# A change to a kernel

A Trainium2 kernel in raw Bass. Each change is traced through the code before it is run; then its result is given, and at the end why.

## The inputs

From the reference program:

~~~python
D_MODEL = 2048
BATCH = 1
SEQ = 512
DEPTH = 1
DEC_BATCH = 8
DEC_SEQ = 16
PAST_LEN = 128
CHUNK = 64
SSM_WIDTH = D_MODEL // 2
SSM_GROUP = 16
SSM_GROUPS = SSM_WIDTH // SSM_GROUP
SSM_STATE = 64
HEAD_DIM = 64
N_HEADS = (D_MODEL // 2) // HEAD_DIM
N_KV_HEADS = max(1, N_HEADS // 8)
GQA_GROUP = N_HEADS // N_KV_HEADS
ATTN_WIDTH = N_HEADS * HEAD_DIM
KV_WIDTH = N_KV_HEADS * HEAD_DIM
WINDOW = 128
BAND_CHUNKS = -(-WINDOW // CHUNK)
SCALE = HEAD_DIM ** -0.5
N_BUCKETS = 32
MAX_DISTANCE = 128
EPS = 1e-6
IN_WIDTH = 2 * SSM_WIDTH + 2 * ATTN_WIDTH + 2 * KV_WIDTH + 2 * D_MODEL
SPLITS = (SSM_WIDTH,
          2 * SSM_WIDTH,
          2 * SSM_WIDTH + ATTN_WIDTH,
          2 * SSM_WIDTH + ATTN_WIDTH + KV_WIDTH,
          2 * SSM_WIDTH + ATTN_WIDTH + 2 * KV_WIDTH,
          2 * SSM_WIDTH + 2 * ATTN_WIDTH + 2 * KV_WIDTH,
          2 * SSM_WIDTH + 2 * ATTN_WIDTH + 2 * KV_WIDTH + D_MODEL)
kernel_name = "hybrid_s5_swa_sink_stream_step"
~~~

The reference program's inputs, by name, type and shape:

~~~text
x_prompt: float32 [1, 512, 2048]
x_sample: float32 [8, 16, 2048]
cache_k: float32 [1, 8, 128, 2, 64]
cache_v: float32 [1, 8, 128, 2, 64]
state_ssm_re: float32 [1, 8, 64, 64]
state_ssm_im: float32 [1, 8, 64, 64]
norm_gain: float32 [1, 2048]
w_in: float32 [1, 2048, 8448]
ssm_a_re: float32 [1, 64, 64]
ssm_a_im: float32 [1, 64, 64]
ssm_log_dt: float32 [1, 64]
ssm_b_re: float32 [1, 64, 64, 16]
ssm_b_im: float32 [1, 64, 64, 16]
ssm_c_re: float32 [1, 64, 16, 64]
ssm_c_im: float32 [1, 64, 16, 64]
ssm_d: float32 [1, 1024]
w_glu: float32 [1, 1024, 1024]
b_glu: float32 [1, 1024]
q_gain: float32 [1, 64]
k_gain: float32 [1, 64]
attn_sinks: float32 [1, 16]
rel_bias: float32 [32, 16]
w_out_a: float32 [1, 1024, 2048]
w_out_b: float32 [1, 1024, 2048]
w_o: float32 [1, 2048, 2048]
~~~

## The kernel

This version passes the check below. Parts that the changes do not touch are left out, as marked.

~~~python
from contextlib import ExitStack
import concourse.bass as bass
from concourse import mybir
F32 = mybir.dt.float32
F32R = mybir.dt.float32r
ALU = mybir.AluOpType
ACT = mybir.ActivationFunctionType
AX = mybir.AxisListType
ds = bass.ds
P = 128
D = 2048
KT = D // P
PROMPT, SB, ST = 512, 8, 16
TOK = PROMPT + SB * ST
HALF = TOK // 2
W = 1024
HT = W // P
GROUPS, CH, NS = 64, 16, 64
PAIRS = GROUPS // 2
STEP = 8
NCH = TOK // STEP
PCH = PROMPT // STEP
BLK = 8
HD, QC, BAND, PAD = 64, 64, 192, 128
SKEYS = PAD + ST
# ... lines 26 to 28 left out
RELW = 256
MASK = -1e30
N_UNITS = 102
U_K, U_V, U_Q, U_Z, U_G, U_GLU, U_OUT, U_WO = 8, 9, 10, 18, 34, 66, 70, 86
# ... lines 33 to 37 left out
class Steps:
    def __init__(self, eng, sem):
        self.eng, self.sem, self.base, self.n = eng, sem, 0, 0
# ... lines 41 to 43 left out
    def wait(self):
        self.eng.wait_ge(self.sem, self.base + self.n)
    def loop(self, i, per):
        self.start = self.base + self.n
        self.base, self.n, self.per = self.start + i * per, 0, per
    def end(self, count):
        assert self.n == self.per, (self.n, self.per)
        self.base, self.n = self.start + self.per * count, 0
def build(nc, xT, gain, wts, cst, onehot, rel_tab, sinks, sinks_s, a_re, a_im, log_dt, b_re, b_im, c_re, c_im,
# ... lines 53 to 57 left out
    u_scr = dram("u_scr", (HT, P, TOK))
# ... lines 59 to 61 left out
    f_scr = dram("f_scr", (16, QC, RELW))
    b_scr = dram("b_scr", (P, PAIRS, 2, P))
    c_scr = dram("c_scr", (P, PAIRS, 2, P))
# ... lines 65 to 69 left out
    def at(name, off, shape, dt=F32):
        return nc.alloc_sbuf_tensor_at(name, shape, dt, offset=SBUF0 + 4 * off)
    X, M, R, T, E, S = 0, 20480, 30720, 43008, 48128, 50688
# ... lines 73 to 79 left out
    mixed = at("mixed", X, [P, KT, TOK])
    mix_hi = at("mix_hi", X + 10240, [P, KT, TOK], F32R)
    mix_lo = at("mix_lo", M, [P, KT, TOK], F32R)
    brb_hi = at("brb_hi", M, [P, HT, TOK], F32R)
# ... lines 84 to 89 stand in the diff
    dI = at("dI", M + 7680, [32, BLK, CH])
    bdiag = at("bdiag", M + 7808, [P, BLK, 2, 2 * CH])
    pt1 = at("pt1", M + 8320, [P, BLK, 2, 2, CH])
    pt2 = at("pt2", M + 8832, [P, BLK, 2, 2, CH])
    U = at("U", M, [P, GROUPS, NCH])
    Bst = [at(f"Bst{i}", M + 5120 + 2048 * i, [P, BLK, 2, P]) for i in range(2)]
# ... lines 96 to 114 left out
    raw = [at(f"raw{i}", R + 2048 * i, [P, D]) for i in range(2)]
    w_hi = [at(f"w_hi{i}", R + 4096 + 4096 * i, [P, D], F32R) for i in range(2)]
    w_lo = [at(f"w_lo{i}", R + 6144 + 4096 * i, [P, D], F32R) for i in range(2)]
    sq = [at(f"sq{i}", T + 640 * i, [P, TOK]) for i in range(2)]
    ssum = at("ssum", T + 1280, [P, TOK])
    sp = {n: at(f"sp_{n}", T + 1920 + 32 * i, [P, PAIRS]) for i, n in enumerate(
        "are aim dt arg mag ang t k ks r rc rs sn cs den lr li nr cr ci x1 x2 p2r p2i p4r p4i y1 y2".split())}
    bre = at("bre", T + 2816, [P, PAIRS, CH])
    bim = at("bim", T + 3328, [P, PAIRS, CH])
    cre = at("cre", T + 3840, [P, PAIRS, CH])
    cim = at("cim", T + 4352, [P, PAIRS, CH])
    hot = at("hot", T + 4864, [32, RELW])
    V = at("V", T, [P, PAIRS, 2, NCH])
# ... lines 128 to 136 left out
    Eb = [at(f"E{i}", E + 640 * i, [P, TOK]) for i in range(4)]
    rinv = at("rinv", S, [P, TOK])
    Qp = at("Qp", S + 640, [HD + 1, 8, QC])
    Hst = at("Hst", S + 1152, [P, 4, 2, NCH])
    ident = at("ident", S + 1792, [P, P])
    bones = at("bones", S + 1920, [P, P])
# ... lines 143 to 150 left out
    bcol = small("bcol", [P, HT])
    qgc = small("qgc", [P, 1])
    kgc = small("kgc", [P, 1])
    sk = small("sk", [P, 8])
    nsk = small("nsk", [P, 8])
    skS = small("skS", [P, 2])
# ... lines 157 to 164 left out
    dsk = small("dsk", [32, PAIRS])
    tab = small("tab", [32, 16])
    diag = small("diag", [32, CH])
    mask_row = at("mask_row", E + 1280, [1, KVW])
    zeros = at("zeros", E + 2056, [P, P])
    fsb = at("fsb", E + 2184, [16, RELW])
    ones = at("ones", E, [P, P])
    vN = at("vN", E, [P, 5, P])
    with ctx:
        def sem(name):
            return ctx.enter_context(nc.semaphore(name))
        ps = ctx.enter_context(nc.psum_tensor("ps", [P, 8, 512], F32))
        x_loaded = [sem(f"x_loaded{k}") for k in range(KT)]
        small_loaded = sem("small_loaded")
# ... lines 179 to 185 stand in the diff
        rel_ready, rel_copied = sem("rel_ready"), sem("rel_copied")
        f_stored = sem("f_stored")
        dve_step, act_step = sem("dve_step"), sem("act_step")
        prep = sem("prep")
        par_dve, par_act = sem("par_dve"), sem("par_act")
# ... lines 191 to 197 stand in the diff
        v_trans, v_copied = sem("v_trans"), sem("v_copied")
# ... lines 199 to 205 stand in the diff
        bias_loaded, m_zeroed = sem("bias_loaded"), sem("m_zeroed")
        zb_loaded, o_loaded = [sem(f"zb_loaded{i}") for i in range(3)], [sem(f"o_loaded{i}") for i in range(2)]
        y_loaded, h_staged, y_done = sem("y_loaded"), sem("h_staged"), sem("y_done")
# ... lines 209 to 222 left out
        kvo_stored = sem("kvo_stored")
        def acc(p):
# ... lines 225 to 230 stand in the diff
            return [t[:, k, :] for t in parts for k in range(t.shape[1])]
        x_tiles = tiles(x_hi), tiles(x_lo)
        g_tiles = tiles(g_hi), tiles(g_lo)
        bra_tiles = tiles(bra_hi), tiles(bra_lo)
# ... lines 235 to 250 stand in the diff
        @block.gpsimd
        def _(pool):
            for k, (part, value) in enumerate(((ones[:], 1.0), (zeros[:], 0.0),
                                               (mask_row[:, PAD:KVW], 0.0), (mask_row[:, 0:PAD], MASK),
                                               (Qp[HD:HD + 1], 1.0))):
# ... lines 256 to 317 stand in the diff
                    for ri in range(2):
                        last = nc.tensor.matmul(ps[0:32, 4 + j // 4, (j % 4) * P:(j % 4 + 1) * P],
                                                bdiag[:, j, ri, :], powers[:, j, 0, ri, 0:P],
                                                start=(ri == 0), stop=(ri == 1))
                last.then_inc(kk_ready, 1)
                for half in range(2):
                    if half:
                        pe.wait_ge(kk_copied, i + 1)
                    for j in range(4):
                        for ri in range(2):
                            s = 2 * j + ri
# ... lines 329 to 344 stand in the diff
            for j in range(5):
# ... lines 346 to 359 stand in the diff
            pe.wait_ge(normed, 9)
            for b in range(8):
# ... lines 362 to 368 stand in the diff
                            col = (2 * (j % 2) + ri) * NCH
                            last = nc.tensor.matmul(ps[64 * g2:64 * g2 + 64, 4 + 2 * (b % 2) + j // 2, col:col + NCH],
                                                    Bst[b // 2 % 2][:, 4 * (b % 2) + j, ri, 64 * g2:64 * g2 + 64],
                                                    U[:, 2 * (4 * b + j) + g2, :], start=True, stop=True)
                last.then_inc(v_ready, 1)
# ... lines 374 to 376 left out
            def y_unit(c):
                pe.wait_ge(y_loaded, 272 * c + 272)
                pe.wait_ge(h_staged, c + 1)
                for g in range(8):
# ... lines 381 to 383 left out
                    for ri in range(2):
                        last = nc.tensor.matmul(out, Cst[r:r + 64, g // 2, ri, :], Hst[r:r + 64, g // 2, ri, :],
                                                start=False, stop=(ri == 1))
                last.then_inc(y_done, 1)
            def scores(c, kv):
                pe.wait_ge(qk_loaded, 64 * c + 32 * kv + 32)
                for j in range(4):
                    last = nc.tensor.matmul(ps[:, 4 + j // 2, (j % 2) * BAND:(j % 2 + 1) * BAND],
                                            Qp[:, 2 * j:2 * j + 2, :].rearrange("p a q -> p (a q)"), Kb[:],
                                            start=True, stop=True)
                last.then_inc(scored, 1)
            def turn():
                for j in range(4):
                    nc.tensor.transpose(ps[:, 6, j * P:(j + 1) * P], Sb[:, j, 0:P], ident[:])
                    last = nc.tensor.transpose(ps[0:64, 7, j * P:(j + 1) * P], Sb[:, j, P:BAND], ident[:])
                last.then_inc(turned, 1)
            def weigh(bank):
                for par in range(2):
# ... lines 402 to 404 left out
                    last = nc.tensor.matmul(out, Vt[:],
                                            PTt[:].rearrange("k (j a q) -> k j a q", j=4, a=2)[:, :, par, :],
                                            start=False, stop=True)
                last.then_inc(pv_done, 1)
            with pe.Fori(0, 8) as c:
# ... lines 410 to 426 left out
                for kv in range(2):
                    last = nc.tensor.matmul(ps[:, 5, kv * SKEYS:(kv + 1) * SKEYS],
# ... lines 429 to 435 left out
                for kv in range(2):
                    nc.tensor.transpose(ps[:, 6, kv * P:(kv + 1) * P], smp[:, kv * SKEYS:kv * SKEYS + P], ident[:])
                    last = nc.tensor.transpose(ps[0:ST, 7, kv * P:(kv + 1) * P],
                                               smp[:, kv * SKEYS + P:(kv + 1) * SKEYS], ident[:])
                last.then_inc(turned, 1)
# ... lines 441 to 444 left out
                for kv in range(2):
                    for par in range(2):
# ... lines 447 to 450 left out
                        last = nc.tensor.matmul(out, Vst[:, 64 * kv:64 * kv + 64],
                                                PTst[:, kv * P:(kv + 1) * P].rearrange("k (j a q) -> k j a q", j=4, a=2)[:, :, par, :],
                                                start=False, stop=True)
                last.then_inc(pv_done, 1)
            def glu_unit(n, p, first=False):
                pe.wait_ge(w_split, n + 1)
                pe.wait_ge(acc_free, n - 1)
                ready = (lambda k: pe.wait_ge(g_split, k + 1)) if first else None
                product(acc4(p, 0), p, 0, HT, g_tiles, ready).then_inc(half_done, 1)
                if first:
                    pe.wait_ge(acc_free, n)
                product(acc4(p, 1), p, HT, HT, g_tiles).then_inc(proj_done, 1)
# ... lines 463 to 467 left out
            def out_unit(n, p, first=False):
                pe.wait_ge(w_split, n + 1)
                pe.wait_ge(acc_free, n - 1)
# ... lines 471 to 473 left out
                ready = (lambda k: pe.wait_ge(bra_split, k + 1)) if first else None
                product(acc4(p, 1), p, HT, HT, bra_tiles, ready).then_inc(proj_done, 1)
# ... lines 476 to 480 left out
            def wo_unit(n, p, ready=None):
                pe.wait_ge(w_split, n + 1)
                pe.wait_ge(acc_free, n - 1)
                product(acc4(p, 0), p, 0, KT, mix_tiles, ready).then_inc(proj_done, 1)
# ... lines 485 to 490 left out
        def _(act):
            def A(out, in_, func, **kw):
                return nc.scalar.activation(out, in_, func, **kw)
# ... lines 494 to 532 stand in the diff
                    A(ssum[:], x_raw[:, 0, :], ACT.Square).then_inc(x_sq, 1)
                else:
# ... lines 535 to 554 stand in the diff
                    act.wait_ge(bt_ready, 2 * i + half + 1)
                    b0 = (6, 4)[half]
                    dst = bT[:, 4 * half:4 * half + 4].rearrange("p (b j) r n -> p b j r n", b=2)
                    src = ps[:, b0:b0 + 2, :].rearrange("p b (j r n) -> p b j r n", j=2, r=2)
                    A(dst[:, :, :, 0], src[:, :, :, 0], ACT.Copy)
# ... lines 560 to 575 stand in the diff
            A(sp["mag"][:], sp["arg"][:], ACT.Exp).then_inc(par_act, 1)
# ... lines 577 to 586 stand in the diff
                A(Eb[2 + p][:], Eb[p][:], ACT.Square).then_inc(sq_done, 1)
            act.wait_ge(pads_stored, 16 * 5)
# ... lines 589 to 601 stand in the diff
                load(k_scr[kv, 0:HD, PAD:KVW], Eb[0][64 * kv:64 * kv + 64, :], kv_stored)
            load(k_out, Eb[0][:, PROMPT - P:TOK], kv_stored)
            load(v_out, Eb[1][:, PROMPT - P:TOK], kv_stored)
            act.wait_ge(v_trans, 1)
            act.wait_ge(kv_stored, 64)
            A(vN[:].rearrange("p j n -> p (j n)")[:, 0:512], ps[:, 6, :], ACT.Copy).then_inc(v_copied, 1)
            A(vN[:, 4, :], ps[:, 7, 0:P], ACT.Copy).then_inc(v_copied, 1)
            act.wait_ge(v_copied, 2)
            load(v_scr[PAD:KVW, :].rearrange("(j p) n -> p j n", p=P), vN[:], kv_stored)
# ... lines 611 to 617 stand in the diff
                    root(Eb[2 + p], 2 * i + p + 2)
                    store_q(i, p)
            def gate(func, scr, n, idx, p, i):
                hi(n + 2, p, i + 1)
                act.wait_ge(acc_free, n + 1)
                A(Eb[p][:], Eb[p][:], func).then_inc(gated, 1)
                act.wait_ge(gated, idx + 1)
                act.dma_start(scr, Eb[p][:]).then_inc(z_stored[p], 16)
            def gate_z(i, p):
                gate(ACT.Silu, z_scr[ds(2 * i + p, 1)].rearrange("a p n -> (a p) n"), U_Z + 2 * i + p, 2 * i + p, p,
                     U_Z // 2 + i)
            for p in range(2):
# ... lines 630 to 637 stand in the diff
            with act.Fori(1, 8) as i:
                for p in range(2):
# ... lines 640 to 648 left out
            def stage_h(c):
                A(Hst[:].rearrange("p j r n -> p (j r n)"),
                  H[:].rearrange("p j r n -> p (j r n)")[:, ds(640 * c, 640)], ACT.Copy).then_inc(h_staged, 1)
# ... lines 652 to 658 left out
            act.wait_ge(q_stored[0], 64)
            act.wait_ge(q_stored[1], 64)
            act.wait_ge(kv_stored, 80)
# ... lines 662 to 673 left out
            def exps(c, k, nh, width):
# ... lines 675 to 679 left out
                A(es[:, 0:nh], dm[:, 0:nh], ACT.Exp).then_inc(exped, 1)
# ... lines 681 to 778 left out
            def load_res(m, p):
                act.dma_start(Eb[p][:], xT[ds(m, 1)].rearrange("a p n -> (a p) n")).then_inc(res_loaded[p], 16)
            act.wait_ge(proj_done, U_WO)
            for t in range(KT):
                act.wait_ge(mix_done, t + 1)
                A(mix_hi[:, t, :], mixed[:, t, :], ACT.Copy).then_inc(mix_hi_done, 1)
# ... lines 785 to 787 left out
            def store_y(m, p):
                act.wait_ge(acc_free, U_WO + m + 1)
                act.dma_start(yT[ds(m, 1)].rearrange("a p n -> (a p) n"), Eb[p][:]).then_inc(out_stored[p], 16)
# ... lines 791 to 801 left out
        def _(dve):
            v = nc.vector
            st = Steps(dve, dve_step)
            for k in range(KT):
                dve.wait_ge(x_hi_done, k + 1)
                v.scalar_tensor_tensor(out=x_lo[:, k, :], in0=x_raw[:, k, :], scalar=gcol[:, k:k + 1],
                                       in1=x_hi[:, k, :].bitcast(F32), op0=ALU.mult,
                                       op1=ALU.subtract).then_inc(x_split, 1)
                dve.wait_ge(x_sq, k + 1)
# ... lines 811 to 823 left out
            def inverse_root(var, count):
                dve.wait_ge(root_ready, count + 1)
                st.inc(v.reciprocal(sq[0][:], sq[0][:]))
                st.wait()
                dve.wait_ge(var_ready, count + 1)
# ... lines 829 to 832 left out
                ts(sq[1][:], sq[1][:], -0.5, 1.5, ALU.mult, ALU.add)
                st.wait()
            dve.wait_ge(ss_ready, 1)
            v.tensor_scalar(halves(rinv[:]), ps[:, 4:6, 0:HALF], 1.0 / D, EPS, ALU.mult, ALU.add).then_inc(var_ready, 1)
# ... lines 837 to 843 stand in the diff
                    return row(t).unsqueeze(2).to_broadcast([P, BLK, CH])
                def bc4(t):
                    return row(t).unsqueeze(2).unsqueeze(3).broadcast_to([P, BLK, 4, CH])
                def power(k):
                    return powers[:, :, :, :, CH * k:CH * k + CH]
                def flat4(t):
                    return t.rearrange("p j a r c -> p j (a r) c")
                tt(pt1[:, :, 0, 0], row(bre), bc(s["cr"]), ALU.mult)
                tt(pt1[:, :, 0, 1], row(bim), bc(s["cr"]), ALU.mult)
                tt(pt2[:, :, 0, 0], row(bre), bc(s["ci"]), ALU.mult)
                tt(pt2[:, :, 0, 1], row(bim), bc(s["ci"]), ALU.mult)
                p0 = power(0)
                st.inc(v.tensor_copy(p0[:, :, 0, 0], row(cre)))
                ts(p0[:, :, 0, 1], row(cim), -1.0, None, ALU.mult)
                st.wait()
                tt(p0[:, :, 1, 0], pt1[:, :, 0, 0], pt2[:, :, 0, 1], ALU.subtract)
                st.inc(v.scalar_tensor_tensor(out=p0[:, :, 1, 1], in0=pt1[:, :, 0, 1], scalar=-1.0,
                                              in1=pt2[:, :, 0, 0], op0=ALU.mult, op1=ALU.subtract))
                st.wait()
                for g2 in range(2):
                    r = slice(64 * g2, 64 * g2 + 64)
# ... lines 865 to 870 stand in the diff
                    nxt = power(k + 1)
                    tt(nxt[:, :, :, 0], pt1[:, :, :, 0], pt2[:, :, :, 1], ALU.add)
                    ins = v.tensor_tensor(nxt[:, :, :, 1], pt1[:, :, :, 1], pt2[:, :, :, 0], ALU.subtract)
                    if k < STEP - 1:
                        st.inc(ins)
                        st.wait()
                    else:
                        ins.then_inc(mats_ready, 1)
            def skip_term(i):
                tt(dI[:], diag[:].unsqueeze(1).broadcast_to([32, BLK, CH]), dsk[:, ds(BLK * i, BLK)].unsqueeze(2).to_broadcast([32, BLK, CH]), ALU.mult)
# ... lines 881 to 896 stand in the diff
            st.wait()
            ts(s["t"], s["ang"], 1.0 / TWO_PI, None, ALU.mult)
# ... lines 899 to 954 left out
                st.wait()
            ts(nsk[:], sk[:], -1.0, None, ALU.mult)
# ... lines 957 to 972 stand in the diff
                    wait()
                v.tensor_tensor(halves(Eb[p][:]), acc(p), halves(rinv[:]), ALU.mult).then_inc(acc_free, 1)
            def norm(count, p, gcolumn):
                dve.wait_ge(norm_ready, count + 1)
                v.tensor_scalar(halves(Eb[2 + p][:]), ps[:, 4 + 2 * p:6 + 2 * p, 0:HALF], 1.0 / HD, EPS,
                                ALU.mult, ALU.add).then_inc(var_ready, 1)
                inverse_root(Eb[2 + p], count + 1)
                tt(sq[0][:], sq[0][:], sq[1][:], ALU.mult)
                st.wait()
                v.scalar_tensor_tensor(out=Eb[p][:], in0=Eb[p][:], scalar=gcolumn[:, 0:1], in1=sq[0][:],
# ... lines 983 to 1000 stand in the diff
                    dve.wait_ge(z_stored[p], 16 * i)
                evac(U_Z + 2 * i + p, p, wait)
            def chunk_step(c, src, dst):
                tt(rc1[:], src, lr8[:], ALU.mult)
# ... lines 1005 to 1009 left out
                st.wait()
            def hcol(c):
# ... lines 1012 to 1022 stand in the diff
                for k in range(9):
                    chunk_step(9 * i + k, hcol(9 * i + k), hcol(9 * i + k + 1))
# ... lines 1025 to 1052 left out
            def g_evac(c, k):
                p = k % 2
                evac(U_G + 4 * c + k, p, lambda: dve.wait_ge(z_stored[p], 32 * c + 16 * (k // 2) + 128))
# ... lines 1056 to 1075 left out
            def copy_pt(c, k, main, tail, rows, cols):
                dve.wait_ge(turned, 3 * c + k + 1)
                st.inc(v.tensor_copy(main[:], ps[:, 6, 0:cols]))
                v.tensor_copy(tail[:], ps[0:rows, 7, 0:cols]).then_inc(pt_copied, 1)
            def gate_o(c, k, bank, cols):
# ... lines 1081 to 1083 left out
                v.tensor_tensor(Ob[:, 0:cols], ps[:, bank, 0:cols], zbt[k][:], ALU.mult).then_inc(o_copied, 1)
# ... lines 1085 to 1164 left out
SMALL = 3
SSM = 13 + 4 + 8
def kernel(**inputs):
# ... lines 1168 to 1172 left out
    def cols(w, nk, nm):
# ... lines 1174 to 1180 left out
    wts = np.concatenate([w_in[0:8], w_in[24:26], w_in[16:24], w_in[8:16], w_in[26:34], w_in[34:66],
# ... lines 1182 to 1185 left out
    cst = np.zeros((3, P, P), np.float32)
    cst[0] = np.eye(P)
    cst[1] = np.kron(np.eye(2), np.ones((HD, HD)))
# ... lines 1189 to 1208 left out
    outs = {"yT": (KT, P, TOK), "h_prompt": (P, PAIRS, 2), "h_sample": (P, PAIRS, 2, SB),
            "k_out": (P, 2 * P), "v_out": (P, 2 * P)}
# ... lines 1211 to 1230 left out
~~~

## The check

Each version is built for the chip and then run in the instruction-level simulator with its race detector on. The run must end, and the outputs must be finite and agree with the reference within bounds. A version can fail by a data race, a semaphore race, a deadlock, NaN or inf, wrong values, a read of memory that it has not written, or a refusal by the build. The simulator fills memory that was never written with NaN and refuses most reads of bytes that still belong to an earlier tile. The race detector takes semaphore waits and drains, with what follows from them, as order. Queue order serves between TensorE's matmuls and transposes, except in the row-tile case below; on another engine it does not order a compute instruction's write after an earlier compute instruction's read, whatever the distance. It also counts as data races, when nothing orders them, two engines on one PSUM bank and 32-partition quadrant, reads included; two matmuls from different row tiles of one tiling mode into one bank and quadrant; and two Pool instructions in which different Q7 cores both read or both write the same 16 partitions, the cores being counted from each operand's start partition. A wait on an engine's compute instruction covers its earlier compute instructions. Most reads of SBUF or PSUM bytes last written under another tensor's name are refused, padding included.

## Change 1, to the kernel above

~~~diff
--- before.py
+++ after.py
@@ -84,6 +84,7 @@
     brb_lo = [at(f"brb_lo{i}", (M + 7680, T + 2560)[i], [P, 4, TOK], F32R) for i in range(2)]
     o_in = [at(f"o_in{i}", (M + 7680, T + 2560)[i], [P, 4, TOK]) for i in range(2)]
     x_raw = at("x_raw", M, [P, KT, TOK])
+    u_raw = [at(f"u_raw{i}", M + 640 * (14 + i), [P, TOK]) for i in range(2)]
     powers = at("powers", M, [P, BLK, 2, 2, (STEP + 1) * CH])
     bT = at("bT", M + 4608, [P, BLK, 2, P])
     kk = at("kk", M + 6656, [32, BLK, P])
@@ -179,7 +180,9 @@
         ssm_loaded = sem("ssm_loaded")
         w_loaded = [sem(f"w_loaded{p}") for p in range(2)]
         w_hi_done, w_split = sem("w_hi_done"), sem("w_split")
-        w0_loaded, w0_hi, w0_split = [sem(f"w0_loaded{q}") for q in range(4)], sem("w0_hi"), sem("w0_split")
+        part_loaded, part_hi, part_split = [sem(f"part_loaded{c}") for c in range(12)], sem("part_hi"), sem("part_split")
+        part_used = sem("part_used")
+        u_first = sem("u_first")
         proj_done, half_done, acc_free = sem("proj_done"), sem("half_done"), sem("acc_free")
         x_hi_done, x_split, x_sq, ssum_done = sem("x_hi_done"), sem("x_split"), sem("x_sq"), sem("ssum_done")
         ss_ready = sem("ss_ready")
@@ -191,7 +194,7 @@
         mats_ready = sem("mats_ready")
         kk_ready, kk_copied, kk_sum = sem("kk_ready"), sem("kk_copied"), sem("kk_sum")
         bt_ready, bt_copied = sem("bt_ready"), sem("bt_copied")
-        blk_stored = sem("blk_stored")
+        blk_stored, c_stored = sem("blk_stored"), sem("c_stored")
         u_stored = [sem(f"u_stored{p}") for p in range(2)]
         sq_done, norm_ready, normed = sem("sq_done"), sem("norm_ready"), sem("normed")
         var_ready, root_ready = sem("var_ready"), sem("root_ready")
@@ -199,7 +202,7 @@
         kv_stored, q_stored = sem("kv_stored"), [sem(f"q_stored{p}") for p in range(2)]
         pads_stored = sem("pads_stored")
         u_loaded, bst_loaded = sem("u_loaded"), [sem(f"bst_loaded{p}") for p in range(2)]
-        v_ready, v_evac = sem("v_ready"), sem("v_evac")
+        v_ready, v_evac = sem("v_ready"), [sem(f"v_evac{p}") for p in range(2)]
         gated = sem("gated")
         z_stored = [sem(f"z_stored{p}") for p in range(2)]
         states_loaded, scan_done, states_out = sem("states_loaded"), sem("scan_done"), sem("states_out")
@@ -225,6 +228,8 @@
             return ps[:, 2 * p:2 * p + 2, 0:HALF]
         def acc4(p, half):
             return ps[:, 4 * p + 2 * half:4 * p + 2 * half + 2, 0:HALF]
+        def quarter(q):
+            return slice(4 * P * q, 4 * P * (q + 1))
         def halves(t):
             return t.rearrange("p (h n) -> p h n", h=2)
         def tiles(*parts):
@@ -235,16 +240,40 @@
         brb_tiles = tiles(brb_hi), tiles(*brb_lo)
         mix_tiles = tiles(mix_hi), tiles(mix_lo)
         G_t, o_t = tiles(*G), tiles(*o_in)
+        def V_part(b):
+            return V[:, 4 * b:4 * b + 4].rearrange("p j r n -> p (j r n)").rearrange("p (b n) -> p b n", b=2)
+        def V_psum(b):
+            return ps[:, 4 + 2 * (b % 2):6 + 2 * (b % 2), 0:4 * NCH]
         block = ctx.enter_context(nc.Block())
         @block.sync
         def _(spe):
             def load(n, slot):
                 spe.dma_start(raw[slot][:], wts[ds(n, 1)].rearrange("a p n -> (a p) n")).then_inc(w_loaded[slot], 16)
             for q in range(4):
-                spe.dma_start(raw[0][:, 512 * q:512 * q + 512], wts[0][:, 512 * q:512 * q + 512]).then_inc(w0_loaded[q], 16)
-            spe.wait_ge(x_split, 6)
-            load(1, 1)
-            with spe.Fori(1, N_UNITS // 2) as i:
+                for p in range(2):
+                    spe.dma_start(raw[p][:, quarter(q)], wts[p][:, quarter(q)]).then_inc(part_loaded[2 * q + p], 16)
+                for k in range(4 * q, 4 * q + 4):
+                    spe.dma_start(x_raw[:, k, :], xT[k]).then_inc(x_loaded[k], 16)
+            for q in range(4):
+                if q < 3:
+                    spe.wait_ge(part_split, 2 * q + 1)
+                else:
+                    spe.wait_ge(w_split, 1)
+                spe.dma_start(raw[0][:, quarter(q)], wts[2][:, quarter(q)]).then_inc(part_loaded[8 + q], 16)
+            for k, (t, src) in enumerate(((sp["are"], a_re), (sp["aim"], a_im), (bre, b_re), (bim, b_im), (cre, c_re),
+                                          (cim, c_im), (dsk, dskip), (bcol, bglu), (qgc, qg), (kgc, kg),
+                                          (ident, cst[0]), (bones, cst[1]),
+                                          (diag, cst[2][0:32, 0:CH]))):
+                spe.dma_start(t[:], src).then_inc(ssm_loaded, 16)
+            for g2 in range(2):
+                spe.dma_start(sp["dt"][64 * g2:64 * g2 + 64, :],
+                              log_dt[g2:g2 + 1, :].broadcast_to([64, PAIRS])).then_inc(ssm_loaded, 16)
+                spe.dma_start(sk[64 * g2:64 * g2 + 64, :], sinks[g2:g2 + 1, :].broadcast_to([64, 8])).then_inc(ssm_loaded, 16)
+            for h in range(8):
+                spe.dma_start(skS[16 * h:16 * h + 16, :], sinks_s[h:h + 1, :].broadcast_to([16, 2])).then_inc(ssm_loaded, 16)
+            spe.wait_ge(w_split, 2)
+            load(3, 1)
+            with spe.Fori(2, N_UNITS // 2) as i:
                 for p in range(2):
                     spe.wait_ge(w_split, 2 * i + p - 1)
                     load(2 * i + p, p)
@@ -256,62 +285,80 @@
                 if k:
                     pool.wait_ge(prep, k)
                 nc.gpsimd.memset(part, value).then_inc(prep, 1)
-            def low(p, part=slice(0, D)):
-                return nc.gpsimd.tensor_tensor(w_lo[p][:, part], raw[p][:, part], w_hi[p][:, part].bitcast(F32),
+            def low(p, cols=slice(0, D)):
+                return nc.gpsimd.tensor_tensor(w_lo[p][:, cols], raw[p][:, cols], w_hi[p][:, cols].bitcast(F32),
                                                ALU.subtract)
             pool.wait_ge(prep, 5)
             for q in range(4):
+                for p in range(2):
+                    if q < 3:
+                        pool.wait_ge(part_hi, 2 * q + p + 1)
+                    else:
+                        pool.wait_ge(w_hi_done, p + 1)
+                    low(p, quarter(q)).then_inc(part_split if q < 3 else w_split, 1)
+            for q in range(4):
                 if q < 3:
-                    pool.wait_ge(w0_hi, q + 1)
+                    pool.wait_ge(part_hi, 6 + q + 1)
                 else:
-                    pool.wait_ge(w_hi_done, 1)
-                low(0, slice(512 * q, 512 * q + 512)).then_inc(w0_split if q < 3 else w_split, 1)
-            pool.wait_ge(w_hi_done, 2)
+                    pool.wait_ge(w_hi_done, 3)
+                low(0, quarter(q)).then_inc(part_split if q < 3 else w_split, 1)
+            pool.wait_ge(w_hi_done, 4)
             low(1).then_inc(w_split, 1)
-            with pool.Fori(1, N_UNITS // 2) as i:
+            with pool.Fori(2, N_UNITS // 2) as i:
                 for p in range(2):
                     pool.wait_ge(w_hi_done, 2 * i + p + 1)
                     low(p).then_inc(w_split, 1)
         @block.tensor
         def _(pe):
-            def product(outs, p, k0, nk, act_tiles, kt_ready=None):
+            def k_tile(outs, p, k, k0, nk, act_tiles):
+                c = (k0 + k) * P
+                hi, lo = act_tiles
+                for w, act in ((w_hi, hi), (w_hi, lo), (w_lo, hi)):
+                    for h in range(2):
+                        last = nc.tensor.matmul(outs[:, h, :], w[p][:, c:c + P],
+                                                act[k][:, h * HALF:(h + 1) * HALF],
+                                                start=(k == 0 and w is w_hi and act is hi),
+                                                stop=(k == nk - 1 and w is w_lo))
+                return last
+            def product(outs, p, k0, nk, act_tiles, before=None):
                 for k in range(nk):
-                    if kt_ready is not None:
-                        kt_ready(k)
-                    c = (k0 + k) * P
-                    hi, lo = act_tiles
-                    for w, act in ((w_hi, hi), (w_hi, lo), (w_lo, hi)):
-                        for h in range(2):
-                            last = nc.tensor.matmul(outs[:, h, :], w[p][:, c:c + P],
-                                                    act[k][:, h * HALF:(h + 1) * HALF],
-                                                    start=(k == 0 and w is w_hi and act is hi),
-                                                    stop=(k == nk - 1 and w is w_lo))
+                    if before is not None:
+                        before(k)
+                    last = k_tile(outs, p, k, k0, nk, act_tiles)
                 return last
-            def in_unit(n, p, first=False, kt_ready=None):
-                if kt_ready is None:
+            def in_unit(n, p, before=None):
+                if before is not parts_of_unit2:
                     pe.wait_ge(w_split, n + 1)
-                if not first:
-                    pe.wait_ge(acc_free, n - 1)
-                product(acc(p), p, 0, KT, x_tiles, kt_ready).then_inc(proj_done, 1)
+                pe.wait_ge(acc_free, n - 1)
+                product(acc(p), p, 0, KT, x_tiles, before).then_inc(proj_done, 1)
             def sum_squares(src, bank, weights):
                 for h in range(2):
                     last = nc.tensor.matmul(ps[:, bank + h, 0:HALF], weights[:], src[:, h * HALF:(h + 1) * HALF],
                                             start=True, stop=True)
                 return last
+            def parts_of_unit2(k):
+                if k in (0, 4, 8):
+                    pe.wait_ge(part_split, 6 + k // 4 + 1)
+                if k == 12:
+                    pe.wait_ge(w_split, 3)
+            for k in range(KT):
+                for p in range(2):
+                    if k in (0, 4, 8):
+                        pe.wait_ge(part_split, 2 * (k // 4) + p + 1)
+                    if k == 12:
+                        pe.wait_ge(w_split, p + 1)
+                    pe.wait_ge(x_split, k + 1)
+                    last = k_tile(acc(p), p, k, 0, KT, x_tiles)
+                    if k == KT - 1:
+                        last.then_inc(proj_done, 1)
+                    elif k % 4 == 3 and p == 0:
+                        last.then_inc(part_used, 1)
             pe.wait_ge(small_loaded, SMALL * 16)
             nc.tensor.matmul(ps[0:16, 6, 0:RELW], tab[:], hot[:], start=True, stop=True).then_inc(rel_ready, 1)
-            def first_ready(k):
-                if k % 4 == 0 and k < 12:
-                    pe.wait_ge(w0_split, k // 4 + 1)
-                if k == 12:
-                    pe.wait_ge(w_split, 1)
-                pe.wait_ge(x_split, k + 1)
-            in_unit(0, 0, True, first_ready)
             pe.wait_ge(ssum_done, 1)
             pe.wait_ge(prep, 5)
             pe.wait_ge(ssm_loaded, SSM * 16)
             sum_squares(ssum, 4, ones).then_inc(ss_ready, 1)
-            in_unit(1, 1, True)
             def ssm_mats(i):
                 pe.wait_ge(mats_ready, i + 1)
                 for j in range(BLK):
@@ -329,16 +376,22 @@
                             last = nc.tensor.transpose(ps[:, (6, 4)[half] + s // 4, (s % 4) * P:(s % 4 + 1) * P],
                                                        powers[:, 4 * half + j, 1, ri, 0:P], ident[:])
                     last.then_inc(bt_ready, 1)
-            with pe.Fori(1, 4) as i:
-                for p in range(2):
-                    in_unit(2 * i + p, p)
-                pe.wait_ge(bt_copied, 2 * i - 2)
-                ssm_mats(i - 1)
+            in_unit(2, 0, parts_of_unit2)
+            in_unit(3, 1)
+            in_unit(4, 0)
+            in_unit(5, 1)
+            pe.wait_ge(rel_copied, 1)
+            pe.wait_ge(var_ready, 1)
+            ssm_mats(0)
+            in_unit(6, 0)
+            in_unit(7, 1)
+            pe.wait_ge(bt_copied, 2)
+            ssm_mats(1)
             in_unit(U_K, 0)
             in_unit(U_V, 1)
+            pe.wait_ge(bt_copied, 4)
+            ssm_mats(2)
             pe.wait_ge(bt_copied, 6)
-            ssm_mats(3)
-            pe.wait_ge(bt_copied, 8)
             pe.wait_ge(sq_done, 1)
             sum_squares(Eb[2], 4, bones).then_inc(norm_ready, 1)
             pe.wait_ge(acc_free, U_V + 1)
@@ -346,14 +399,23 @@
                 last = nc.tensor.transpose(ps[:, 6 + j // 4, (j % 4) * P:(j % 4 + 1) * P],
                                            Eb[1][:, j * P:(j + 1) * P], ident[:])
             last.then_inc(v_trans, 1)
-            with pe.Fori(0, 4) as i:
-                for p in range(2):
-                    in_unit(U_Q + 2 * i + p, p)
-                for p in range(2):
-                    pe.wait_ge(sq_done, 2 * i + p + 2)
-                    pe.wait_ge(normed, 2 * i + 1)
-                    pe.wait_ge(v_copied, 2)
-                    sum_squares(Eb[2 + p], 4 + 2 * p, bones).then_inc(norm_ready, 1)
+            def q_squares(j):
+                pe.wait_ge(sq_done, j + 2)
+                pe.wait_ge(normed, j)
+                sum_squares(Eb[2 + j % 2], 4 + 2 * (j % 2), bones).then_inc(norm_ready, 1)
+            in_unit(U_Q, 0)
+            in_unit(U_Q + 1, 1)
+            pe.wait_ge(normed, 1)
+            pe.wait_ge(v_copied, 2)
+            ssm_mats(3)
+            pe.wait_ge(bt_copied, 8)
+            for j in range(2):
+                q_squares(j)
+            for i in range(1, 4):
+                in_unit(U_Q + 2 * i, 0)
+                in_unit(U_Q + 2 * i + 1, 1)
+                for p in range(2):
+                    q_squares(2 * i + p)
             for p in range(2):
                 in_unit(U_Z + p, p)
             pe.wait_ge(u_loaded, 16 * 8)
@@ -362,7 +424,7 @@
                 if b % 2 == 0:
                     pe.wait_ge(bst_loaded[b // 2 % 2], 16 * (b // 4 + 1))
                 if b >= 2:
-                    pe.wait_ge(v_evac, b - 1)
+                    pe.wait_ge(v_evac[b % 2], b // 2)
                 for j in range(4):
                     for g2 in range(2):
                         for ri in range(2):
@@ -494,39 +556,27 @@
             def load(out, src, s):
                 act.dma_start(out, src).then_inc(s, 16)
             def hi(n, p, k):
-                act.wait_ge(w_loaded[p], 16 * k + 16 * p)
+                act.wait_ge(w_loaded[p], 16 * k + 16 * p - 16)
                 act.wait_ge(proj_done, n - 1)
                 A(w_hi[p][:], raw[p][:], ACT.Copy).then_inc(w_hi_done, 1)
             load(gcol[:], gain, small_loaded)
             load(tab[:], rel_tab, small_loaded)
             load(hot[:], onehot, small_loaded)
+            def hi_part2(q):
+                act.wait_ge(part_loaded[8 + q], 16)
+                if q < 3:
+                    act.wait_ge(part_used, q + 1)
+                else:
+                    act.wait_ge(proj_done, 1)
+                A(w_hi[0][:, quarter(q)], raw[0][:, quarter(q)], ACT.Copy).then_inc(part_hi if q < 3 else w_hi_done, 1)
             for k in range(KT):
-                load(x_raw[:, k, :], xT[k], x_loaded[k])
-            for k, (t, src) in enumerate(((sp["are"], a_re), (sp["aim"], a_im), (bre, b_re), (bim, b_im), (cre, c_re),
-                                          (cim, c_im), (dsk, dskip), (bcol, bglu), (qgc, qg), (kgc, kg),
-                                          (ident, cst[0]), (bones, cst[1]),
-                                          (diag, cst[2][0:32, 0:CH]))):
-                load(t[:], src, ssm_loaded)
-            for g2 in range(2):
-                load(sp["dt"][64 * g2:64 * g2 + 64, :], log_dt[g2:g2 + 1, :].broadcast_to([64, PAIRS]), ssm_loaded)
-                load(sk[64 * g2:64 * g2 + 64, :], sinks[g2:g2 + 1, :].broadcast_to([64, 8]),
-                     ssm_loaded)
-            for h in range(8):
-                load(skS[16 * h:16 * h + 16, :],
-                     sinks_s[h:h + 1, :].broadcast_to([16, 2]), ssm_loaded)
-            act.wait_ge(rel_ready, 1)
-            A(fsb[:], ps[0:16, 6, 0:RELW], ACT.Copy).then_inc(rel_copied, 1)
-            act.wait_ge(rel_copied, 1)
-            load(f_scr, fsb[:].unsqueeze(1).broadcast_to([16, QC, RELW]), f_stored)
-            for k in range(KT):
-                if k in (0, 2, 4, 6):
-                    q = k // 2
-                    act.wait_ge(w0_loaded[q], 16)
-                    A(w_hi[0][:, 512 * q:512 * q + 512], raw[0][:, 512 * q:512 * q + 512],
-                      ACT.Copy).then_inc(w0_hi if q < 3 else w_hi_done, 1)
-                if k == 14:
-                    act.wait_ge(w_loaded[1], 16)
-                    A(w_hi[1][:], raw[1][:], ACT.Copy).then_inc(w_hi_done, 1)
+                if k % 4 == 0:
+                    q = k // 4
+                    for p in range(2):
+                        act.wait_ge(part_loaded[2 * q + p], 16)
+                        A(w_hi[p][:, quarter(q)], raw[p][:, quarter(q)], ACT.Copy).then_inc(part_hi if q < 3 else w_hi_done, 1)
+                if k >= KT - 2:
+                    hi_part2(k - KT + 2)
                 act.wait_ge(x_loaded[k], 16)
                 A(x_hi[:, k, :], x_raw[:, k, :], ACT.Copy, scale=gcol[:, k:k + 1]).then_inc(x_hi_done, 1)
                 if k == 0:
@@ -535,20 +585,39 @@
                     if k > 2:
                         act.wait_ge(dve_step, k - 2)
                     A(sq[k % 2][:], x_raw[:, k, :], ACT.Square).then_inc(x_sq, 1)
+            for q in (2, 3):
+                hi_part2(q)
+            act.wait_ge(x_split, KT)
+            for p in range(2):
+                act.wait_ge(proj_done, p + 1)
+                A(halves(u_raw[p][:]), acc(p), ACT.Copy).then_inc(acc_free, 1)
+            def root(var, count):
+                act.wait_ge(var_ready, count + 1)
+                A(sq[0][:], var[:], ACT.Sqrt).then_inc(root_ready, 1)
+            root(rinv, 0)
+            act.wait_ge(w_loaded[1], 16)
+            act.wait_ge(proj_done, 2)
+            A(w_hi[1][:], raw[1][:], ACT.Copy).then_inc(w_hi_done, 1)
+            act.wait_ge(rel_ready, 1)
+            A(fsb[:], ps[0:16, 6, 0:RELW], ACT.Copy).then_inc(rel_copied, 1)
+            act.wait_ge(rel_copied, 1)
+            load(f_scr, fsb[:].unsqueeze(1).broadcast_to([16, QC, RELW]), f_stored)
             act.wait_ge(prep, 5)
             for kv in range(2):
                 load(k_scr[kv, 0:HD, 0:PAD], zeros[0:HD, :], pads_stored)
                 load(k_scr[kv, HD:HD + 1, :], mask_row[:], pads_stored)
             load(v_scr[0:PAD, :], zeros[:], pads_stored)
-            def root(var, count):
-                act.wait_ge(var_ready, count + 1)
-                A(sq[0][:], var[:], ACT.Sqrt).then_inc(root_ready, 1)
-            root(rinv, 0)
             def store_u(n, p, i):
                 hi(n + 2, p, i + 1)
                 act.wait_ge(acc_free, n + 1)
                 act.dma_start(u_scr[ds(n, 1)].rearrange("a p n -> (a p) n"), Eb[p][:]).then_inc(u_stored[p], 16)
+            def store_c(i):
+                act.wait_ge(mats_ready, i + 1)
+                for r in range(2):
+                    act.dma_start(c_scr[:, ds(BLK * i, BLK), r],
+                                  powers[:, :, 0, r, CH:(STEP + 1) * CH]).then_inc(c_stored, 16)
             def ssm_evac(i):
+                store_c(i)
                 act.wait_ge(kk_ready, i + 1)
                 A(kk[:], ps[0:32, 4:6, :].rearrange("p b (j n) -> p (b j) n", j=4), ACT.Copy).then_inc(kk_copied, 1)
                 for half in range(2):
@@ -560,16 +629,14 @@
                     A(dst[:, :, :, 1], src[:, :, :, 1], ACT.Copy, scale=-1.0).then_inc(bt_copied, 1)
                 act.wait_ge(bt_copied, 2 * i + 2)
                 act.dma_start(b_scr[:, ds(BLK * i, BLK)], bT[:]).then_inc(blk_stored, 16)
-                for r in range(2):
-                    act.dma_start(c_scr[:, ds(BLK * i, BLK), r],
-                                  powers[:, :, 0, r, CH:(STEP + 1) * CH]).then_inc(blk_stored, 16)
                 act.wait_ge(kk_sum, i + 1)
                 for g2 in range(2):
                     act.dma_start(m_scr.rearrange("(j a) c n -> a c j n", a=2)[g2][:, ds(BLK * i, BLK)],
                                   kk[16 * g2:16 * g2 + 16]).then_inc(blk_stored, 16)
-                act.wait_ge(blk_stored, 80 * i + 80)
-            for p in range(2):
-                store_u(p, p, 0)
+                act.wait_ge(blk_stored, 48 * i + 48)
+            for p in range(2):
+                act.wait_ge(u_first, p + 1)
+                act.dma_start(u_scr[p], Eb[p][:]).then_inc(u_stored[p], 16)
             act.wait_ge(ssm_loaded, SSM * 16)
             A(sp["dt"][:], sp["dt"][:], ACT.Exp).then_inc(par_act, 1)
             act.wait_ge(par_dve, 1)
@@ -577,10 +644,12 @@
             act.wait_ge(par_dve, 2)
             A(sp["sn"][:], sp["rs"][:], ACT.Sin).then_inc(par_act, 1)
             A(sp["cs"][:], sp["rc"][:], ACT.Sin).then_inc(par_act, 1)
-            with act.Fori(1, 4) as i:
+            for p in range(2):
+                store_u(2 + p, p, 1)
+            for i in range(2, 4):
                 for p in range(2):
                     store_u(2 * i + p, p, i)
-                ssm_evac(i - 1)
+                ssm_evac(i - 2)
             def square(n, p, i):
                 hi(n + 2, p, i + 1)
                 act.wait_ge(acc_free, n + 1)
@@ -589,13 +658,7 @@
             act.wait_ge(f_stored, 16)
             square(U_K, 0, U_K // 2)
             hi(U_V + 2, 1, U_V // 2 + 1)
-            ssm_evac(3)
-            act.wait_ge(u_stored[0], 64)
-            act.wait_ge(u_stored[1], 64)
-            for s in range(STEP):
-                load(U[16 * (7 - s):16 * (8 - s)], u_scr.rearrange("t (g c) (s k) -> s c (t g) k", g=8, s=STEP)[s], u_loaded)
-            for b in range(2):
-                load(Bst[b][:], b_scr[:, BLK * b:BLK * b + BLK], bst_loaded[b])
+            ssm_evac(2)
             root(Eb[2], 1)
             act.wait_ge(normed, 1)
             for kv in range(2):
@@ -611,7 +674,19 @@
             def store_q(i, p):
                 act.wait_ge(normed, 2 * i + p + 2)
                 act.dma_start(q_scr[ds(4 * i + 2 * p, 2)].rearrange("a d n -> (a d) n"), Eb[p][:]).then_inc(q_stored[p], 16)
-            with act.Fori(0, 4) as i:
+            for p in range(2):
+                square(U_Q + p, p, U_Q // 2)
+            ssm_evac(3)
+            for p in range(2):
+                root(Eb[2 + p], p + 2)
+                store_q(0, p)
+            act.wait_ge(u_stored[0], 64)
+            act.wait_ge(u_stored[1], 64)
+            for s in range(STEP):
+                load(U[16 * (7 - s):16 * (8 - s)], u_scr.rearrange("t (g c) (s k) -> s c (t g) k", g=8, s=STEP)[s], u_loaded)
+            for b in range(2):
+                load(Bst[b][:], b_scr[:, BLK * b:BLK * b + BLK], bst_loaded[b])
+            with act.Fori(1, 4) as i:
                 for p in range(2):
                     square(U_Q + 2 * i + p, p, U_Q // 2 + i)
                 for p in range(2):
@@ -630,8 +705,8 @@
                 gate_z(0, p)
             for b in range(8):
                 act.wait_ge(v_ready, b + 1)
-                A(V[:, 4 * b:4 * b + 4].rearrange("p j r n -> p (j r n)").rearrange("p (b n) -> p b n", b=2),
-                  ps[:, 4 + 2 * (b % 2):6 + 2 * (b % 2), 0:4 * NCH], ACT.Copy).then_inc(v_evac, 1)
+                if b % 2 == 0:
+                    A(V_part(b), V_psum(b), ACT.Copy).then_inc(v_evac[0], 1)
                 if b in (1, 3):
                     load(Bst[b // 2][:], b_scr[:, BLK * (b // 2 + 2):BLK * (b // 2 + 3)], bst_loaded[b // 2])
             load(hs_in[:], states, states_loaded)
@@ -837,7 +912,7 @@
             inverse_root(rinv, 0)
             tt(rinv[:], sq[0][:], sq[1][:], ALU.mult)
             st.wait()
-            def mats(i):
+            def mats(i, between=None):
                 def row(t):
                     return t[:, ds(BLK * i, BLK)]
                 def bc(t):
@@ -865,6 +940,8 @@
                     for ri in range(2):
                         ts(bdiag[r, :, ri, CH * g2:CH * g2 + CH], p0[r, :, 1, ri], (1.0, -1.0)[ri], None, ALU.mult)
                 for k in range(STEP):
+                    if k == STEP // 2 and between is not None:
+                        between()
                     tt(flat4(pt1[:]), flat4(power(k)), bc4(s["lr"]), ALU.mult)
                     tt(flat4(pt2[:]), flat4(power(k)), bc4(s["li"]), ALU.mult)
                     st.wait()
@@ -881,16 +958,17 @@
                 dve.wait_ge(kk_copied, i + 1)
                 st.wait()
                 v.tensor_tensor(kk[:, :, 0:CH], kk[:, :, 0:CH], dI[:], ALU.add).then_inc(kk_sum, 1)
-            def evac_u(n, p, i, first):
+            def scale_u(p, src):
+                return v.tensor_tensor(Eb[p][:].rearrange("q (s h k) -> q h k s", s=STEP, h=2),
+                                       src.rearrange("q h (k s) -> q h k s", s=STEP),
+                                       rinv[:].rearrange("q (h k s) -> q h k s", h=2, s=STEP), ALU.mult)
+            def evac_u(n, p, i):
                 dve.wait_ge(proj_done, n + 1)
-                if not first:
-                    dve.wait_ge(u_stored[p], 16 * i)
-                v.tensor_tensor(Eb[p][:].rearrange("q (s h k) -> q h k s", s=STEP, h=2),
-                                acc(p).rearrange("q h (k s) -> q h k s", s=STEP),
-                                rinv[:].rearrange("q (h k s) -> q h k s", h=2, s=STEP),
-                                ALU.mult).then_inc(acc_free, 1)
-            for p in range(2):
-                evac_u(p, p, 0, True)
+                dve.wait_ge(u_stored[p], 16 * i)
+                scale_u(p, acc(p)).then_inc(acc_free, 1)
+            for p in range(2):
+                dve.wait_ge(acc_free, p + 1)
+                scale_u(p, halves(u_raw[p][:])).then_inc(u_first, 1)
             dve.wait_ge(par_act, 1)
             tt(s["ang"], s["aim"], s["dt"], ALU.mult)
             v.tensor_tensor(s["arg"], s["are"], s["dt"], ALU.mult).then_inc(par_dve, 1)
@@ -957,16 +1035,20 @@
             ts(nskS[:], skS[:], -1.0, None, ALU.mult)
             st.inc(v.memset(bdiag[:], 0.0))
             st.wait()
-            with dve.Fori(1, 4) as i:
-                st.loop(i - 1, 44)
-                dve.wait_ge(blk_stored, 80 * i - 80)
-                mats(i - 1)
-                for p in range(2):
-                    evac_u(2 * i + p, p, i, False)
-                skip_term(i - 1)
-            st.end(3)
-            dve.wait_ge(blk_stored, 80 * 3)
-            mats(3)
+            def block_free(i):
+                dve.wait_ge(bt_ready, 2 * i)
+                dve.wait_ge(c_stored, 32 * i)
+            for p in range(2):
+                evac_u(2 + p, p, 1)
+            for i in range(2, 4):
+                if i > 2:
+                    block_free(i - 2)
+                mats(i - 2)
+                for p in range(2):
+                    evac_u(2 * i + p, p, i)
+                skip_term(i - 2)
+            block_free(2)
+            mats(2)
             def evac(n, p, wait=None):
                 dve.wait_ge(proj_done, n + 1)
                 if wait is not None:
@@ -983,18 +1065,21 @@
                                        op0=ALU.mult, op1=ALU.mult).then_inc(normed, 1)
             evac(U_K, 0, lambda: dve.wait_ge(u_stored[0], 64))
             evac(U_V, 1, lambda: dve.wait_ge(u_stored[1], 64))
+            skip_term(2)
+            norm(0, 0, kgc)
+            block_free(3)
+            mats(3, lambda: evac(U_Q, 0, lambda: dve.wait_ge(kv_stored, 80)))
+            evac(U_Q + 1, 1)
             skip_term(3)
-            norm(0, 0, kgc)
-            with dve.Fori(0, 4) as i:
-                st.loop(i, 10)
-                for p in range(2):
-                    def wait(p=p):
-                        dve.wait_ge(kv_stored, 80)
-                        dve.wait_ge(q_stored[p], 16 * i)
-                    evac(U_Q + 2 * i + p, p, wait)
+            for p in range(2):
+                norm(p + 1, p, qgc)
+            with dve.Fori(1, 4) as i:
+                st.loop(i - 1, 10)
+                for p in range(2):
+                    evac(U_Q + 2 * i + p, p, lambda: dve.wait_ge(q_stored[p], 16 * i))
                 for p in range(2):
                     norm(2 * i + p + 1, p, qgc)
-            st.end(4)
+            st.end(3)
             def z_evac(i, p):
                 def wait():
                     dve.wait_ge(q_stored[p], 64)
@@ -1012,11 +1097,15 @@
                 return H[:, :, :, ds(c, 1)].rearrange("p j r o -> p j (r o)")
             for p in range(2):
                 z_evac(0, p)
+            for b in range(1, 8, 2):
+                dve.wait_ge(v_ready, b + 1)
+                v.tensor_copy(V_part(b), V_psum(b)).then_inc(v_evac[1], 1)
             dve.wait_ge(v_ready, 8)
             v.memset(Mst[:], 0.0).then_inc(m_zeroed, 1)
             st.inc(v.memset(hcol(0), 0.0))
             st.wait()
-            dve.wait_ge(v_evac, 8)
+            for p in range(2):
+                dve.wait_ge(v_evac[p], 4)
             with dve.Fori(0, 7) as i:
                 st.loop(i, 36)
                 z_evac(i + 1, 0)
~~~

### Trace

1. Hunks in order.
 - Layout: `u_raw[i]` at `M + 640*(14+i)`, on top of `x_raw[:, 14]` and `x_raw[:, 15]`.
 - Semaphores: `w0_*` becomes `part_*`; `part_used`, `u_first`, `c_stored` and a two-way `v_evac` are added.
 - Helpers: `quarter`, `V_part`, `V_psum`.
 - SP: units 0, 1 and 2 load in quarters; x and the small parameters move here from ACT; the loop starts at unit 4.
 - Pool: `low` by quarter for units 0, 1, 2, then unit 3, then the loop.
 - PE: units 0 and 1 interleave by k; `ssm_mats` moves to new places; the Q loop is partly unrolled; the `v_evac` wait is split by parity.
 - ACT: `hi_part2`, copies of `acc(p)` to `u_raw`, `store_c`, new constants 48 and `-16`; later blocks reordered; even V blocks only.
 - DVE: `mats(i, between)`, `scale_u`, `block_free`, unrolled U loop, odd V blocks.

2. Weight loads. Does `hi` wait for the right DMA? `w_loaded[1]` gets units 3, 5, 7; `w_loaded[0]` gets 4, 6, 8. `hi(4, 0, 2)` waits 32 - 16 = 16, unit 4. `hi(5, 1, 2)` waits 32, unit 5. `hi(10, 0, 5)` waits 64, the fourth load in slot 0, unit 10. In the SP loop i=2, p=0 waits `w_split` 3, which is unit 2's last quarter. The counts agree.

3. Quarter pipeline. ACT's `part_hi` runs 1..6 at k=0, 4, 8, then 7..9 in `hi_part2(0..2)`; `w_hi_done` is 1, 2 at k=12 and 3 in `hi_part2(3)`. Pool waits match. Could unit 2 overwrite `w_hi[0]` quarter 0 too early? `part_used` 1 comes from k=3, p=0, and PE had waited on `part_split` 1, so Pool has read it too. Could raw be overwritten early? SP waits `part_split` 2q+1 (1, 3, 5), Pool's p=0 increment, which follows `part_hi`. For q=3 it waits `w_split` 1. Deadlock? At k=14 ACT waits for PE's k=3, at k=15 for k=7; PE needs `x_split` 4 and 8, long since reachable. Closed.

4. `u_raw`, with x_raw beneath it. The writes are
 `act.wait_ge(x_split, KT)`, `act.wait_ge(proj_done, p + 1)`, `A(halves(u_raw[p][:]), acc(p), ACT.Copy)`.
 Earlier accesses to columns 14 and 15: the SP DMA, ACT's x_hi copy, DVE's `x_lo` subtract, and ACT's `A(sq[k % 2][:], x_raw[:, k, :], ACT.Square).then_inc(x_sq, 1)`.
 Which of them does `x_split` 16 cover? DVE reaches that increment after `dve.wait_ge(x_hi_done, 16)`, so the DMA, DVE's read, and ACT's instructions up to the x_hi copy for k=15 are covered. Square(14) precedes that copy, so `u_raw[0]` on column 14 is safe.
 Square(15) comes after it. DVE waits for `x_sq` 16 only after issuing the instruction that raises `x_split` to 16, so `x_split` says nothing about Square(15).

5. Does another ACT wait between Square(15) and the write of `u_raw[1]` cover it? The waits are listed:
 - `part_loaded[10]`: SP issued it after `part_split` 5, which goes back to `part_hi` 5, at k=8.
 - `part_used` 3: PE at k=11.
 - `part_loaded[11]`: after `w_split` 1, back to `w_hi_done` 1, at k=12.
 - `proj_done` 1 and 2: PE had waited `part_split` up to 6, `w_split` 1 and 2, and `x_split` 16. Those lead to ACT's k=12 copies and its x_hi copy for k=15.
 - `dve_step` 13, taken before Square(15) itself.
 `ssum_done` would depend on Square(15), but PE waits for it after both `proj_done` increments. Pool's unit-2 work waits on later `part_hi` values, but PE's first two units do not wait for that.
 So nothing ACT waited for follows Square(15). Only ACT's queue order separates the read of `x_raw[:, 15]` from the write of the same 640 words, and the check does not accept queue order for a compute instruction's write after an earlier compute instruction's read outside TensorE, whatever the distance. These ACT lines are all printed. This is a data race, met on every schedule.

6. Readers of `u_raw`. DVE waits `acc_free` p+1, ACT's own increments; DVE adds to `acc_free` only after both, so no mixing. PE's `in_unit(2)` and `in_unit(3)` wait `acc_free` 1 and 2. pt2 at M+8832..9344 overlaps `u_raw[0]`, but DVE's many `st.wait()` calls come before `mats(0)`, so its read is covered there.

7. PSUM order. `ssm_mats(0)` waits `rel_copied` 1 and `var_ready` 1 before banks 4..7. `ssm_mats(1)` and `(2)` wait `bt_copied` 2 and 4; `ssm_mats(3)` waits `normed` 1 and `v_copied` 2; the q sums wait `bt_copied` 8. No two engines share a bank unordered.

8. Block buffers. `block_free(1)` waits `bt_ready` 2 and `c_stored` 32: PE's last read of powers and both C stores. bT and kk have 1+2 stores per block, 48, matching `blk_stored` 48i+48. Closed.

9. Reordered tail. Does `evac(U_Q)` inside `mats(3)` deadlock? It waits `kv_stored` 80, issued by ACT after `normed` 1, which DVE supplies before `mats(3)`. ACT's square of U_Q needs that evac, not the end of `mats(3)`. No cycle. The unrolled norms use counts 1, 2, then 3..8.

10. V split. Even blocks use banks 4..5 and ACT, odd ones 6..7 and DVE; PE waits `v_evac[b % 2]` ≥ b//2, so b=2 needs 1 and b=7 needs 3. DVE finally waits 4 on each. Closed.

11. Weighing. Counts, banks and dependency cycles close. The one fault is step 5: the write of `u_raw[1]` over `x_raw[:, 15]` with ACT's own Square(15) not waited for. It occurs early, and no schedule gives it an order the detector accepts. In time the write would almost surely land later, so values would likely be right, but the forecast is a reported data race.

Verdict before the run: it fails with a data race (chance of passing: 14 in 100).

### Result

The version failed with a data race.

~~~text
RaceCondition: Single-core race (core 0)
READ(gcol_162) without proper synchronization with prior op WRITE(gcol_162) that updates small_loaded to 16, but this READ only waited on small_loaded >= 0. The prior op is SDMA packets on HWDGE queue of Activation (qActDynamicHW) engines 0,1,2,3,4,5,6,7,8,9,10,11,12,13,14,15 (#0 on engine 0).
Prior Instruction I-4643 : ACT DMACopy out=[dt.float32@gcol_162_set:[[16, 128], [1, 16]]] in=[dt.float32@in_gain_set:[[16, 128], [1, 16]]] queue=qActDynamicHW mode=Copy oob_is_err=True cce_op=AluOpType.bypass single_packet=False ant_dge_precooked=True  update:S[small_loaded]+=16
Current Instruction I-4651 : ACT Activation wait:S[x_loaded0]>=16 out=[dt.float32r@x_hi_49_set:[[10240, 128], [1, 640]]] in=[dt.float32@x_raw_64_set:[[10240, 128], [1, 640]], 0, dt.float32@gcol_162_set:[[16, 128], [1, 1]], 0] func=ActivationFunctionType.Copy  update:S[x_hi_done]++1
~~~

## Trying a fix

`I-4651` is ACT's first `x_hi` copy: it waits `x_loaded0` 16 and reads `gcol` as `scale`, but has waited 0 on `small_loaded`, which the load `I-4643` raises to 16. Formerly ACT's early `act.wait_ge(rel_ready, 1)`, after PE's `small_loaded` wait, covered that load; moving it below the loop set off the fault. A wait for `SMALL * 16` before the loop supplies the order, to DVE too through `x_hi_done`.

At least one more fault remains behind it. Step 5's Square(15) needs `x_sq` 16 before the `u_raw` writes. Step 8 missed one: C stores left `blk_stored`, and DVE waits `c_stored` only to 96, so block 3's stores may still read `powers` when U's loads overwrite it. ACT must wait 128 there.

~~~diff
--- before.py
+++ after.py
@@ -570,4 +570,5 @@
                     act.wait_ge(proj_done, 1)
                 A(w_hi[0][:, quarter(q)], raw[0][:, quarter(q)], ACT.Copy).then_inc(part_hi if q < 3 else w_hi_done, 1)
+            act.wait_ge(small_loaded, SMALL * 16)
             for k in range(KT):
                 if k % 4 == 0:
@@ -589,4 +590,5 @@
                 hi_part2(q)
             act.wait_ge(x_split, KT)
+            act.wait_ge(x_sq, KT)
             for p in range(2):
                 act.wait_ge(proj_done, p + 1)
@@ -681,4 +683,5 @@
                 root(Eb[2 + p], p + 2)
                 store_q(0, p)
+            act.wait_ge(c_stored, 32 * 4)
             act.wait_ge(u_stored[0], 64)
             act.wait_ge(u_stored[1], 64)
~~~

Three small loads give 48, sixteen squares give `x_sq` 16, and four blocks of two C stores give `c_stored` 128. Every producer is issued before its wait and none depends on the waiting instruction, so no deadlock arises. The waits order `gcol`, column 15 of `x_raw` and `powers`; the last also covers the C data for later ACT loads. The remaining risk is another hidden race, most likely at a left-out line; a pass is likelier than not. Chance of passing: 77 in 100.

The patched version passed the check.

The run confirms that the patch as a whole passes; no hunk was tested alone, and it was not run on a chip. It cures the fault and keeps the change. The reason given for the third wait, from "Step 8 missed one" on, is false: block 3's C stores cannot still be reading `powers` when U's loads write there. The `b_scr` store follows the C stores on the same rings, its writes come after their reads, and ACT's `blk_stored` 192 already covers it. Nor is the third wait needed to order the writes of block 3's C stores: every other wait on `c_stored` stops at 96, but the increment of the later `b_scr` store lands on the same rings only after their writes, and ACT's `blk_stored` 192 waits for it. The loads of `c_scr` stand in left-out lines.

## Why change 1 failed

The deciding rule is in the Trainium skill's DMA page: data has landed only once the full semaphore increment has arrived, and nothing orders DMAs across engines. On a chip the first `x_hi` copy could therefore read a stale gain and give wrong numbers (not run); the small load would likely land first, but nothing guarantees it.

The trace in hindsight. The outcome was reached by a cause other than the reported one. Steps 4 and 5 decided it, on Square(15) against `u_raw[1]`; no step examined the `gcol` load. Step 1 passed over the moved `act.wait_ge(rel_ready, 1)` with "later blocks reordered". Step 1 is also loose in two places: the three loads on `small_loaded` stay on ACT, so not all "the small parameters move here", and PE's Q loop is unrolled wholly, not partly.

Step 11 is false: "The one fault is step 5". There were at least two, and the `gcol` read comes at k=0, before Square(15).

The second fault stands up on the printed lines, though no message reports it, since the failing run stopped earlier. The patched version does not have it: `act.wait_ge(x_sq, KT)` orders all 16 squares before the copies. The recounted semaphore values in steps 2, 3, 8 and 10 agree with the code, and step 8's "Closed" holds for the SBUF buffers that it names.

To carry over. When a block holding a wait is moved behind other code on its engine, list everything that wait ordered, directly or indirectly, and check that each access now ahead of it is still ordered, by its own wait or through another engine's.
